# A change to a kernel

A Trainium2 kernel in Tile. Each change is traced through the code before it is run; then its result is given, and at the end why.

## The inputs

From the reference program:

~~~python
D_MODEL = 1024
BATCH = 1
SEQ = 512
DEPTH = 1
HEAD_DIM = 64
BLK = 128
RMS_EPS = 1e-6
NSA_HEADS = 8
NSA_KV_GROUPS = 2
NSA_CMP_LEN = 32
NSA_CMP_STRIDE = 16
NSA_CMP_HIDDEN = 256
NSA_SLC_LEN = 64
NSA_N_SEL = 16
NSA_WINDOW = 512
DIL_CONFIGS = ((128, 1), (512, 4), (2048, 16))
DIL_HEADS_PER_GROUP = 4
DIL_HEADS = DIL_HEADS_PER_GROUP * len(DIL_CONFIGS)
D_FF = ((8 * D_MODEL // 3 + 127) // 128) * 128
Q_NSA = NSA_HEADS * HEAD_DIM
KV_NSA = NSA_KV_GROUPS * HEAD_DIM
GATE_NSA = NSA_HEADS * 3
QKV_DIL = DIL_HEADS * HEAD_DIM
IN_DIM = Q_NSA + 6 * KV_NSA + GATE_NSA + 3 * QKV_DIL + 2 * D_MODEL
DIL_OUT = DIL_HEADS_PER_GROUP * HEAD_DIM
kernel_name = "hybrid_nsa_dilated_macaron_block"
_drawn_inputs = setup_inputs
def setup_inputs(seed: int = 0) -> dict:
    key = jax.random.key(seed)
    ks = iter(jax.random.split(key, 32))
    def w(shape, fan_in):
        return jax.random.normal(next(ks), (DEPTH,) + shape, jnp.float32) * fan_in ** -0.5
    def gain():
        return 1.0 + 0.01 * jax.random.normal(next(ks), (DEPTH, D_MODEL), jnp.float32)
    inp = {}
    inp["x"] = jax.random.normal(next(ks), (BATCH, SEQ, D_MODEL), jnp.float32)
    inp["ffn1_pre"] = gain()
    inp["ffn1_post"] = gain()
    inp["ffn1_w_gate"] = w((D_MODEL, D_FF), D_MODEL)
    inp["ffn1_w_up"] = w((D_MODEL, D_FF), D_MODEL)
    inp["ffn1_w_down"] = w((D_FF, D_MODEL), D_FF)
    inp["mix_pre"] = gain()
    inp["mix_post"] = gain()
    inp["w_in"] = w((D_MODEL, IN_DIM), D_MODEL)
    inp["nsa_pe_k"] = 0.1 * jax.random.normal(next(ks), (DEPTH, NSA_CMP_LEN, HEAD_DIM), jnp.float32)
    inp["nsa_w_ck1"] = w((NSA_CMP_LEN * HEAD_DIM, NSA_CMP_HIDDEN), NSA_CMP_LEN * HEAD_DIM)
    inp["nsa_w_ck2"] = w((NSA_CMP_HIDDEN, HEAD_DIM), NSA_CMP_HIDDEN)
    inp["nsa_pe_v"] = 0.1 * jax.random.normal(next(ks), (DEPTH, NSA_CMP_LEN, HEAD_DIM), jnp.float32)
    inp["nsa_w_cv1"] = w((NSA_CMP_LEN * HEAD_DIM, NSA_CMP_HIDDEN), NSA_CMP_LEN * HEAD_DIM)
    inp["nsa_w_cv2"] = w((NSA_CMP_HIDDEN, HEAD_DIM), NSA_CMP_HIDDEN)
    inp["w_nsa_o"] = w((Q_NSA, D_MODEL), Q_NSA)
    inp["w_dil_o"] = w((DIL_OUT, D_MODEL), DIL_OUT)
    inp["w_mix_out"] = w((D_MODEL, D_MODEL), D_MODEL)
    inp["ffn2_pre"] = gain()
    inp["ffn2_post"] = gain()
    inp["ffn2_w_gate"] = w((D_MODEL, D_FF), D_MODEL)
    inp["ffn2_w_up"] = w((D_MODEL, D_FF), D_MODEL)
    inp["ffn2_w_down"] = w((D_FF, D_MODEL), D_FF)
    return inp
def setup_inputs(seed=0):
    import zlib
    import numpy as np
    out = dict(_drawn_inputs(seed))
    spreads = {}
    factors = {'ffn1_pre': 6.258,
     'ffn1_post': 8.0,
     'mix_pre': 5.249,
     'mix_post': 47.695,
     'nsa_pe_k': 8.0,
     'ffn2_pre': 64.0,
     'ffn2_post': 64.0,
     'nsa_pe_v': 8.0}
    for name, (base, spread) in spreads.items():
        noise = np.random.default_rng([zlib.crc32(name.encode()), seed]).standard_normal(out[name].shape)
        drawn = base * np.exp(spread * noise) if base else spread * noise
        out[name] = __import__('jax').numpy.asarray(drawn.astype(out[name].dtype))
    for name, factor in factors.items():
        out[name] = (out[name] * factor).astype(out[name].dtype)
    return out
~~~

## The kernel

This version passes the check below. Parts that the changes do not touch are left out, as marked.

~~~python
from contextlib import ExitStack
import concourse.bass as bass
import concourse.tile as tile
from concourse import mybir
from concourse.masks import make_identity
F32 = mybir.dt.float32
F32R = mybir.dt.float32r
BF16 = mybir.dt.bfloat16
I32 = mybir.dt.int32
AF = mybir.ActivationFunctionType
OP = mybir.AluOpType
AX = mybir.AxisListType
PSUM = bass.MemoryType.PSUM
P = 128
D = 1024
S = 512
KT = D // P
NT = S // P
DFF = 2816
NF = DFF // P
MIX_TAIL = 8
BUSY = 19
RESET = 4
PLAIN = 2
AHEAD = 2
STAGED = 5
SHIFT = 48
KEEP = 4
X_TAGS = ("of", "of") + ("CB",) * 9
SUMS = [(p,) for p in range(11)] + [(11, 12)]
GATES_AHEAD = 4
LAG = 2
EPS = 1e-6
NCMP = 31
FILL = 1e36
FLOOR = 1e32
C_Q, C_KC, C_VC, C_KS, C_VS, C_KW, C_VW, C_G = 0, 512, 640, 768, 896, 1024, 1152, 1280
C_QD, C_KD, C_VD, C_GA = 1304, 2072, 2840, 3608
SLOTS = dict(x=8, Q=4, KA=4, KB=4, V=4, W=2, SP=11, PT=8, of=2, ring=3, CB=1, dm=1)
E_TAGS = ["Q"] * 4 + ["KA"] * 4 + ["KB"] * 4 + ["x"] * 8 + ["of"] * 2
LATER = 3
LATER_TAGS = ["KB"] * 4 + ["x"] * 4, ["KA"] * 2 + ["of"] * 2 + ["x"] * 4 + ["KB"] * 4 + ["x"] * 3 + ["SP"]
T_TAGS = ["SP"] * 11 + ["dm"]
SPLIT_TAGS = dict(X=["Q"] * 4 + ["KA"] * 2, O=["V"] * 4 + ["KA"] * 2 + ["KB"] * 4 + ["PT"] * 8 + ["W"] * 2 + ["CB", "ring"],
                  Y=["Q"] * 4 + ["KA"] * 2 + ["SP"] * 6)
HOLD_TAGS = ["SP"] * 8 + ["Q"] * 4
PS_BUFS = dict(S=3, T=2, V=1, F=2)
PS_TAGS = [t for t in PS_BUFS for _ in range(PS_BUFS[t])]
AFTER_FFN, AFTER_MIX = ("SS", "FF", "SS", "TT"), ("SS", "TT", "FF", "SV")
class Layer:
    def __init__(self, ctx, tc, a):
        self.tc, self.nc, self.a = tc, tc.nc, a
        self.pool = ctx.enter_context(tc.tile_pool(name="sb", bufs=1))
        self.psum = ctx.enter_context(tc.tile_pool(name="ps", bufs=1, space=PSUM))
        self.nps = 0
        self.half = []
        self.layout()
        self.consts()
    def layout(self):
        for tag, shape, bufs in (("mhalf", [P, 1], 1), ("mark", [P, 1], 1), ("gcol", [P, KT], 1), ("ssum", [P, NT], 1)):
            self.sbt(tag, shape, bufs=bufs)
        for tag in ("x", "V", "PT", "W", "ring", "CB", "Q", "KA", "KB", "of"):
            self.slot(tag)
        self.wide()
        self.raw_tile([2, D])
        self.sbt("tmp", [P, D], bufs=2)
        self.wpair([2 * S])
        self.x_pair(0)
        self.slot("SP")
        self.slot("dm")
    def x_pair(self, shift):
        t = self.sbt("xhl", [P, 2 * KT * S + SHIFT], F32R)
        t = t[:, shift:shift + 2 * KT * S].rearrange("p (m k c) -> p m k c", m=2, k=KT)
        return t[:, 0], t[:, 1]
    def wide(self, dt=F32):
        return self.pool.tile([P, 2 * S], dt, name="CP_s", tag="CP", bufs=2)
    def slot(self, tag, dt=F32, shape=(P, S)):
        if tag == "CP":
            if not self.half:
                t = self.wide(dt)
                self.half = [t[:, S:]]
                return t[:, :S]
            return self.half.pop()
        return self.pool.tile(list(shape), dt, name=tag + "_s", tag=tag, bufs=SLOTS[tag])
    def sbt(self, tag, shape, dt=F32, bufs=1):
        return self.pool.tile(list(shape), dt, name=tag + "_t", tag=tag, bufs=bufs)
    def bank(self, tag=None):
        if tag is None:
            tag = PS_TAGS[self.nps % 8]
            self.nps += 1
        return self.psum.tile([P, S], F32, name="pb_" + tag, tag="p" + tag, bufs=PS_BUFS[tag])
    def consts(self):
        nc, a = self.nc, self.a
        self.ident = self.sbt("ident", [P, P])
        make_identity(nc, self.ident)
        self.mhalf = self.sbt("mhalf", [P, 1])
        nc.vector.memset(self.mhalf, -0.5)
    def raw(self, src, shape):
        r = self.pool.tile([P] + list(shape), F32, name="raw", tag="raw", bufs=3)
        self.nc.sync.dma_start(r, src)
        return r
    def wpair(self, shape):
        n = 1
        for s in shape:
            n *= s
        out = []
        for tag in ("whi", "wlo"):
            w = self.pool.tile([P, 1024], F32R, name=tag, tag=tag, bufs=3)[:, :n]
            if len(shape) == 2:
                w = w.rearrange("p (a b) -> p a b", b=shape[1])
            out.append(w)
        return out
    def split(self, dsthi, dstlo, src):
        self.last_cast = self.nc.scalar.copy(dsthi, src).ins
        self.last_sub = self.nc.vector.tensor_sub(dstlo, src, dsthi.bitcast(F32)).ins
    def wslots(self, src, tag):
        out = [], []
        for h in range(2):
            w = [self.slot(tag, F32R).rearrange("p (k f) -> p k f", k=4) for _ in range(2)]
            self.split(w[0], w[1], src[:, 4 * h:4 * h + 4])
            for o, v in zip(out, w):
                o.extend(v[:, k] for k in range(4))
        return out
    def ktiles(self, w):
        return [[v[:, k] for k in range(KT)] for v in w]
    def wsplit(self, src, shape):
        hi, lo = self.wpair(shape)
        self.split(hi, lo, src)
        return hi, lo
    def mm3(self, out, lhi, llo, rhi, rlo, start, stop, skip=False):
        mm = self.nc.tensor.matmul
        mm(out, lhi, rhi, start=start, stop=False, skip_group_check=skip)
        mm(out, lhi, rlo, start=False, stop=False, skip_group_check=skip)
        self.last_mm = mm(out, llo, rhi, start=False, stop=stop, skip_group_check=skip).ins
    def meansq(self, src, n, f=1.0, scale=None):
        junk = self.sbt("junk", [P, S], BF16)
        s = self.sbt("ss", [P, 1], bufs=8)
        self.nc.scalar.activation(junk[:, :n], src, AF.Square, scale=f * D ** -0.5 if scale is None else scale, accum_out=s)
        return s
    def rstd(self, parts, f=1.0):
        nc = self.nc
        eps = f * f * EPS
        v = self.sbt("rs", [P, 1], bufs=4)
        if len(parts) == 2:
            nc.vector.tensor_scalar(v, parts[0], parts[1], eps, op0=OP.add, op1=OP.add)
        else:
            nc.vector.tensor_scalar(v, parts[0], eps, None, op0=OP.add)
        r = self.sbt("rs2", [P, 1], bufs=4)
        nc.gpsimd.tensor_tensor(out=r, in0=v, in1=self.mhalf, op=OP.pow)
        return r
    def gains(self, vecs):
        out = []
        for v in vecs:
            gs = [self.slot("CP") for _ in range(2)] if v is not None else None
            for h in range(2 if gs else 0):
                self.nc.sync.dma_start(gs[h], v[h * S:(h + 1) * S].partition_broadcast(P))
            out.append(gs)
        return out
    def row_spread(self, v, tags):
        nc = self.nc
        ones = self.sbt("ones", [1, P])
        nc.vector.memset(ones, 1.0)
        out = []
        for h in range(2):
            row = self.slot("SP")[0:1]
            nc.scalar.dma_start(row, v[h * S:(h + 1) * S].unsqueeze(0))
            b = self.bank(tags[h])
            nc.tensor.matmul(b, ones, row, start=True, stop=True)
            out.append(b)
        return out
    def new_xT(self, shift):
        self.xht, self.xlt = self.x_pair(shift)
        self.xh = [self.xht[:, k] for k in range(KT)]
        self.xl = [self.xlt[:, k] for k in range(KT)]
    def squares(self, t):
        return [self.meansq(x, S) for x in self.x[2 * t:2 * t + 2]]
    def norm_steps(self, t, pre, tags):
        nc = self.nc
        xn = self.sbt("tmp", [P, D], bufs=2)
        c = slice(t * P, (t + 1) * P)
        xh, xl = self.xht, self.xlt
        pt = {}
        def scale(h, r):
            hc = slice(h * S, (h + 1) * S)
            nc.vector.scalar_tensor_tensor(xn[:, hc], self.x[2 * t + h], r, pre[h], op0=OP.mult, op1=OP.mult)
        def transpose(h):
            pt[h] = self.bank(tags[h])
            for j in range(4):
                nc.tensor.transpose(pt[h][:, j * P:(j + 1) * P], xn[:, (4 * h + j) * P:(4 * h + j + 1) * P], self.ident)
        def cast(h):
            self.last_cast = nc.scalar.copy(xh[:, 4 * h:4 * h + 4, c], pt[h].rearrange("p (j c) -> p j c", j=4)).ins
        def rest(h):
            ks = slice(4 * h, 4 * h + 4)
            nc.vector.tensor_sub(xl[:, ks, c], pt[h].rearrange("p (j c) -> p j c", j=4), xh[:, ks, c].bitcast(F32))
        return scale, transpose, cast, rest
    def norm_T(self, t, pre, tags, sq=None):
        r = self.rstd(sq or self.squares(t))
        scale, transpose, cast, rest = self.norm_steps(t, pre, tags)
        for h in range(2):
            scale(h, r)
        def transposes():
            for h in range(2):
                transpose(h)
                cast(h)
                rest(h)
        return transposes
    def down(self, acts, wload, nk, tail, tags, post, finish):
        nc = self.nc
        gain = None
        self.pending = []
        ms0, y0 = [], []
        for d in range(2):
            banks = [self.bank(tag) for tag in ("STFV", "STFS")[d]]
            held = []
            def mm(t, k, w):
                c = slice(t * P, (t + 1) * P)
                hi, lo = acts[k]
                self.mm3(banks[t], hi[:, c], lo[:, c], w[0], w[1], k == 0, k == nk - 1)
            for k0 in range(0, nk, 2):
                src = wload(d, k0)
                if d == 1 and k0 >= nk - tail:
                    for j in range(2):
                        w = [self.slot(tags.pop(0), F32R) for _ in range(2)]
# ... lines 224 to 230 left out
            if d == 0:
                gain = post()
                for t in range(NT):
                    ms0.append(self.meansq(banks[t], S))
                    nc.vector.tensor_mul(banks[t], banks[t], gain[0][0])
                    y0.append(banks[t])
                continue
            for t in range(NT):
                for k, w in held:
                    mm(t, k, w)
                if t in (1, 2) and self.pending:
                    self.pending.pop(0)()
                r = self.rstd([ms0[t], self.meansq(banks[t], S)])
                y1 = self.slot("ring")
                nc.vector.tensor_mul(y1, banks[t], gain[0][1])
                for x, y in ((self.x[2 * t], y0[t]), (self.x[2 * t + 1], y1)):
                    nc.vector.scalar_tensor_tensor(x, y, r, x, op0=OP.mult, op1=OP.add)
                finish(t, gain[1])
    def ring_of(self, gu, wd, td, tiles, loaded):
        NP = NF // 2
        self.order = [((h, p, f), gu[h, p, f]) for p in range(NP) for f in range(2) for h in range(2)][loaded:]
        for name, w in (("B11", wd[0, 0]), ("T2", td[0]), ("T3", td[3]), ("T1", td[2]), ("B21", wd[1, 0]), ("B22", wd[1, 1]),
                        ("T4", td[1])):
            self.order += [((name, k), w[:, k:min(k + 2, NP)]) for k in range(0, NP, 2)]
        self.blocks_of = {}
        self.spare = []
        for t in tiles:
            for f in range(2):
                self.refill(t[:, f])
    def spares(self):
        for _ in range(2):
            self.spare.append(self.wide())
            self.refill(self.spare[-1])
    def refill(self, v):
        if self.order and not (len(self.order[0][0]) == 2 and any(v is u for u in self.spare)):
            key, src = self.order.pop(0)
            dst = v
            if len(key) == 2:
                dst = v[:, :src.shape[1] * S].rearrange("p (k d) -> p k d", d=S)
            self.last_refill = self.nc.sync.dma_start(dst, src).ins
            self.blocks_of[key] = v
    def raw_tile(self, shape):
        return self.pool.tile([P] + list(shape), F32, name="raw", tag="raw", bufs=3)
    def ffn(self, gu, wd, td, post, finish, xsrc, aside=None, opened=None):
        nc = self.nc
        NP = NF // 2
        later = LATER if opened else NP
        chains = {}
        def blk(p, h, f):
            return self.blocks_of[h, p, f]
        def view(w):
            return [w[:, n * S:(n + 1) * S].rearrange("p (k f) -> p k f", k=4) for n in range(2)]
        def entry(src, slots=False):
            if slots:
                hi, lo = [], []
                for n in range(2):
                    w = [self.slot("SP", F32R) for _ in range(2)]
                    self.split(w[0], w[1], src[:, n * S:(n + 1) * S])
                    for o, v in zip((hi, lo), w):
                        o.append(v.rearrange("p (k f) -> p k f", k=4))
                return hi, lo
            return [view(w) for w in self.wsplit(src, [D])]
        def mms(w, h, n, b, lo=0, hi=S):
            c = slice(lo, hi)
            for j in range(4):
                k = 4 * h + j
                self.mm3(b[:, c], w[0][n][:, j], w[1][n][:, j], self.xh[k][:, c], self.xl[k][:, c], k == 0, k == KT - 1)
        def weight_sums(p):
            put = nc.gpsimd.dma_start
            add = lambda dst, src: put(dst, src, accum_op=OP.add)
            part = lambda q, e, h: wd[e, h, :, q]
            new, one, two = p < NP, 0 <= p - 1 < NP, 0 <= p - 2
            if new:
                chains[p] = r = [self.slot("PT") for _ in range(2)]
                for e in range(2):
                    put(r[e], part(p, e, 1))
            if one:
                add(chains[p - 1][0], part(p - 1, 1, 1))
            if two:
                add(chains[p - 2][0], part(p - 2, 1, 0))
            if new:
                add(r[1], part(p, 0, 1))
                add(r[0], part(p, 0, 0))
            if one:
                put(td[0, :, p - 1], chains[p - 1][0])
            if two:
                put(td[1, :, p - 2], chains[p - 2][0])
            if new:
                for e in range(2):
                    put(td[2 + e, :, p], r[e])
        e_tags, t_tags = list(E_TAGS), list(T_TAGS)
        row = opened["row"] if opened else None
        E = []
        kept = {}
        def swiglu(dst, g, u, c):
            if row is not None:
                nc.vector.tensor_mul(g, g, row[:, c])
            nc.scalar.activation(dst, g, AF.Silu)
            nc.vector.tensor_mul(dst, dst, u)
        def sums(p, ev, od):
            h = slice(0, 256), slice(256, 512)
            x, y = self.slot(X_TAGS[p] if opened else "CB" if p < KEEP else "PT"), self.slot("ring")
            nc.vector.tensor_sub(x[:, h[0]], ev[:, h[1]], od[:, h[1]])
            nc.vector.tensor_sub(x[:, h[1]], ev[:, h[0]], ev[:, h[1]])
            nc.vector.tensor_sub(ev[:, h[1]], x[:, h[0]], ev[:, h[0]])
            nc.vector.tensor_add(y[:, 0:256], od[:, h[0]], ev[:, h[1]])
            with self.tc.issue_after(self.last_refill):
                nc.sync.dma_start(self.odram[p], od)
                if opened or p < KEEP:
                    nc.sync.dma_start(self.sxdram[p], x)
                else:
                    kept[p] = x
                nc.sync.dma_start(self.ydram[p // 2][:, h[p % 2]], y[:, 0:256])
            E.append(ev)
            if opened:
                sums_behind(ev[:, 0:1], p + 1)
        def split_even(p):
            if p < later:
                hi, lo = [self.slot(e_tags.pop(0), F32R) for _ in range(2)]
                self.split(hi, lo, E[p])
                E[p] = hi, lo
        def sums_behind(src, n):
            mark = self.sbt("mark", [P, 1])
            behind = nc.gpsimd.tensor_copy(mark, src).ins
            with self.tc.issue_after(behind):
                for q in SUMS[n]:
                    weight_sums(q)
        banks = dict(opened["banks"]) if opened else {}
        if opened:
            tops = opened["tops"]
            sums_behind(row[:, 0:1], 0)
        else:
            ents = []
            self.ring_of(gu, wd, td, [self.raw_tile([2, D]) for _ in range(3)], 0)
            for f in range(2):
                for h in range(2):
                    w = entry(blk(0, h, f), len(ents) == 3)
                    self.refill(blk(0, h, f))
                    ents.append(w)
                    for n in range(2):
                        if h == 0:
                            banks[f, n] = self.bank("TTFS"[2 * f + n])
                        mms(w, h, n, banks[f, n], 0, 2 * P)
                    if len(ents) in (2, 3) and self.pending:
                        self.pending.pop(0)()
            self.spares()
            self.nps = 7
            for f in range(2):
                for h in range(2):
                    for n in range(2):
                        mms(ents[2 * f + h], h, n, banks[f, n], 2 * P, S)
        def entered(p, h, f):
            w = entry(blk(p, h, f))
            self.last_w = w[0][1]
            self.refill(blk(p, h, f))
            return w
        for p in range(PLAIN):
            acts = []
            for f in range(2):
                key = 2 * p + f
                if p:
                    ws = [None if (key, 0) in banks and h == 0 else entered(p, h, f) for h in range(2)]
                    bs = [banks[key, n] if (key, n) in banks else self.bank() for n in range(2)]
                    for h in range(2):
                        for n in range(2):
                            if ws[h]:
                                mms(ws[h], h, n, bs[n])
                else:
                    bs = [banks[f, n] for n in range(2)]
                act = self.slot("W" if f else "ring")
                swiglu(act, bs[0], bs[1], slice(0, S))
                acts.append(act)
            sums(p, *acts)
            if p == 0 and not opened:
                tops = self.token_sums(t_tags)
            split_even(p)
        t4 = tops["T4"]
        for m in range(len(t4)):
            n = 4 // len(t4)
            c = slice(m * n, m * n + n), slice(256, 512)
            self.split(self.xht[:, c[0], c[1]], self.xlt[:, c[0], c[1]], t4[m])
        tops.update(T4=self.xop(0, 256), B11=self.xop(0, 0), B21=self.xop(4, 0), B22=self.xop(4, 256))
        def product(w, top, b, start):
            for n in range(2):
                for j in range(4):
                    self.mm3(b[:, n * 256:(n + 1) * 256], w[0][n][:, j], w[1][n][:, j], tops[top][0](j), tops[top][1](j),
                             start and n == 0 and j == 0, False, True)
        state = {}
        def prep(p, name):
            st = state.setdefault(p, {})
            if name == "P1":
                src = blk(p, 0, 0)
            elif name == "P2":
# ... lines 424 to 433 left out
                src = blk(p, 0, 1)
            elif name == "P4":
                src = blk(p, 1, 1)
            else:
                src = blk(p, 1, 0)
                nc.vector.tensor_sub(src, src, st["s"][1])
            st[name] = entry(src)
            if name == "P6":
                nc.vector.tensor_sub(blk(p, 0, 1), blk(p, 0, 0), blk(p, 0, 1))
                self.refill(blk(p, 0, 0))
            elif name in ("P7", "P4", "P3"):
                self.refill(src)
        def run(p, name):
            st = state[p]
            w = st.pop(name)
            bank, top = dict(P1="XB11", P2="YB21", P6="XT2", P5="ZT1", P7="XT3", P4="XT4", P3="ZB22")[name][0:1], \
                dict(P1="B11", P2="B21", P6="T2", P5="T1", P7="T3", P4="T4", P3="B22")[name]
            start = name in ("P1", "P2", "P5")
            if start:
                st[bank] = self.bank()
            with self.tc.issue_after(self.last_mm):
                if p == PLAIN and name == "P1":
                    for _ in range(RESET):
                        nc.tensor.matmul(st[bank][:, 0:256], self.last_w[:, 0], self.last_w[:, 2:4].rearrange("p k f -> p (k f)"), start=True, stop=True)
                product(w, top, st[bank], start)
        def finished(i, p, name):
            st = state[p]
            t0, t1 = slice(0, 256), slice(256, 512)
            if name in ("P1", "P6", "P7"):
                v = self.slot("V")
                nc.scalar.copy(v, st["X"])
                st[name + "c"] = v
            if name in ("P2", "P7") and "od" not in st:
                st["ev"] = self.slot(LATER_TAGS[0][p - later] if p >= later else "ring")
                st["od"] = self.slot("W")
            if name == "P2":
                v = st["P1c"]
                nc.vector.tensor_add(v, st["Y"], v)
                swiglu(st["ev"][:, t0], v[:, t0], v[:, t1], t0)
            elif name == "P7":
                nc.vector.tensor_add(v, st["Z"], v)
                swiglu(st["od"][:, t1], v[:, t0], v[:, t1], t1)
            elif name == "P4":
                b = st["X"]
                swiglu(st["od"][:, t0], b[:, t0], b[:, t1], t0)
            elif name == "P3":
                v = st["P6c"]
                nc.vector.tensor_add(v, st["Z"], v)
                swiglu(st["ev"][:, t1], v[:, t0], v[:, t1], t1)
                ev, od = st["ev"], st["od"]
                late.extend(((i + (5 if p == NP - 2 else 1), lambda: sums(p, ev, od)), (i + (5 if p == NP - 2 else 3), lambda: split_even(p))))
                del state[p]
        todo = [(PLAIN, "P1")]
        for p in range(PLAIN, NP):
            if p + 1 < NP:
                todo += [(p, n) for n in ("P2", "P6", "P5", "P7")] + [(p + 1, "P1"), (p, "P4"), (p, "P3")]
            else:
                todo += [(p, n) for n in ("P6", "P5", "P7", "P2", "P4", "P3")]
        done, first = 0, {}
        late = []
        def do_late(i):
            while late and late[0][0] <= i:
                with self.tc.issue_after(self.last_sub):
                    late.pop(0)[1]()
        for i, (p, name) in enumerate(todo):
            while done < len(todo) and done <= i + AHEAD:
                with self.tc.issue_after(self.last_sub) if done else ExitStack():
                    prep(*todo[done])
                done += 1
            do_late(i)
            run(p, name)
            if p == NP - 1 and name in ("P4", "P3"):
                k0 = 2 * len(first)
                r = self.blocks_of.pop(("B11", k0))
                with self.tc.issue_after(self.last_sub):
                    first[k0] = self.wsplit(r.rearrange("p (k d) -> p k d", d=S), [2, S])
                self.refill(r)
            finished(i, p, name)
        do_late(len(todo) + 3)
        self.ffn_down(first, E, later, kept, wd, td, post, finish, xsrc, aside, opened)
    def xop(self, k, c):
        return [lambda j, v=v: v[k + j][:, c:c + 256] for v in (self.xh, self.xl)]
    def keep_sum(self, tags, parts):
        out = [], []
        for t in parts:
            w = [self.slot(tags.pop(0), F32R).rearrange("p (j c) -> p j c", j=2) for _ in range(2)]
            self.split(w[0], w[1], t)
            for o, v in zip(out, w):
                o.append(v)
        return [lambda j, v=v: v[j // 2][:, j % 2] for v in out]
# ... lines 524 to 527 left out
        def diff(dst, a, b):
            part = lambda v, k: v[:, k[0]:k[0] + 4, k[1]].bitcast(F32)
            if isinstance(b, tuple):
                t = self.sbt("tmp", [P, 4, 256], bufs=2)
                nc.vector.tensor_sub(t, part(self.xlt, a), part(self.xlt, b))
                nc.vector.tensor_sub(dst, part(self.xht, a), part(self.xht, b))
            else:
                t = part(self.xlt, a)
                nc.vector.tensor_sub(dst, part(self.xht, a), b)
            nc.vector.tensor_add(dst, dst, t)
        def keep(name, t):
            out[name] = self.keep_sum(tags, [t[:, 0:2], t[:, 2:4]])
# ... lines 540 to 556 left out
        def diff(k, c, b):
            t = new()
            for j in range(4):
                nc.vector.scalar_tensor_tensor(t[j // 2][:, j % 2], xt[k + j][:, c], g[:, k + j:k + j + 1], b(j),
                                               op0=OP.mult, op1=OP.subtract)
            return t
        def less(a, b):
            t = new()
            for j in range(4):
                nc.vector.tensor_sub(t[j // 2][:, j % 2], a(j), b(j))
            return t
# ... lines 568 to 580 left out
    def ffn_down(self, first, E, later, kept, wd, td, post, finish, xsrc, aside, opened):
        nc = self.nc
        NP = NF // 2
        tags = {n: list(v) for n, v in SPLIT_TAGS.items()}
        xh, xl = self.x_pair(0)
# ... lines 586 to 588 left out
        def stage(n):
            for _ in range(n):
                if srcs:
                    nm, i = srcs.pop(0)
                    t = self.slot("SP")
                    d = {"X": self.sxdram, "O": self.odram, "Y": self.ydram}[nm][i]
                    c = slice(0, 256) if nm == "Y" and 2 * i + 1 == NP else slice(0, S)
                    nc.sync.dma_start(t[:, c], d[:, c])
                    staged[nm, i] = t, c
        def split_next(nm):
# ... lines 599 to 611 left out
            parts[nm].append((hi, lo))
        def product(a, wname, banks, start, stop, side=None, tail=0, keep=None, between=None, ahead=None):
            held = []
            def mm(t, k, w):
                hi, lo = a(k, t)
                self.mm3(banks[t], hi, lo, w[0], w[1], start and k == 0, stop and k == NP - 1, True)
            for k0 in range(0, NP, 2):
                m = min(2, NP - k0)
                r = self.blocks_of.pop((wname, k0), None)
                src = r is not None and r[:, :m * S].rearrange("p (k d) -> p k d", d=S)
                if keep and k0 + m > NP - tail:
                    for j in range(m):
                        w = [self.slot(keep.pop(0), F32R) for _ in range(2)]
                        self.split(w[0], w[1], src[:, j])
                        held.append((k0 + j, w))
                    self.refill(r)
                    if side:
                        side(k0 + m - 1)
                    continue
                if r is None:
                    hi, lo = first.pop(k0)
                else:
                    hi, lo = self.wsplit(src, [m, S])
                    self.refill(r)
                if ahead:
                    with self.tc.issue_after(self.last_sub):
                        ahead(k0)
                for j in range(m):
                    k = k0 + j
                    if k >= NP - tail:
                        held.append((k, (hi[:, j], lo[:, j])))
                    else:
                        for t in range(2):
                            mm(t, k, (hi[:, j], lo[:, j]))
                    if side:
                        side(k)
            for t in range(2):
                for n, (k, w) in enumerate(held):
                    mm(t, k, w)
                    if t and n == 2 and between:
                        between(1)
                if t == 0 and between:
                    between(0)
        def half(lst, off):
            return lambda k, t: [v[:, off + t * P:off + (t + 1) * P] for v in lst[k]]
        def quarter(k, t):
            o = (k % 2) * 256 + t * P
            return [v[:, o:o + P] for v in parts["Y"][k // 2]]
        e_tags = list(LATER_TAGS[1])
        def halves_of(k0):
            for k in range(max(later, k0 + 2), min(k0 + 4, NP)):
                hi, lo = [self.slot(e_tags.pop(0), F32R) for _ in range(2)]
                self.split(hi, lo, E[k])
                E[k] = hi, lo
# ... lines 666 to 693 left out
        def square(t, y):
            return self.meansq(y, S, 2.0, scale=opened["cols"][:, t:t + 1] if opened else None)
        def factor(t, parts):
            r = self.rstd(parts, 2.0)
            if opened:
                nc.vector.tensor_mul(r, r, opened["rs"][:, t:t + 1])
            return r
        def scaled(t, h, y):
            ms[t, h] = square(t, y)
            nc.vector.tensor_mul(y, y, gain[0][h])
        def update(t, ys, r=None):
            if r is None:
                r = factor(t, [ms[t, 0], ms[t, 1]])
            for h in range(2):
                x = self.x[2 * t + h]
                nc.vector.scalar_tensor_tensor(x, ys[h], r, x, op0=OP.mult, op1=OP.add)
# ... lines 710 to 714 left out
        def settle(k):
            if k == 3:
                scaled(1, 1, d[1])
                for t in range(2):
                    update(t, (a[t], d[t]))
            elif k == 5:
                for t in range(2):
                    finish(t, gain[1])
        def between(t):
            if t == 0:
                scaled(2, 0, c[0])
            if self.pending:
                self.pending.pop(0)()
# ... lines 728 to 734 left out
    def wcols(self, segs):
        w = self.a["w_in"][0]
        n = sum(s[1] for s in segs)
        r = self.pool.tile([P, KT, n], F32, name="raw", tag="raw", bufs=3)
        o = 0
        for c, m in segs:
            self.nc.sync.dma_start(r[:, :, o:o + m], w[:, c:c + m].rearrange("(k p) f -> p k f", p=P))
            o += m
        return r
    def proj_T(self, src, bank=None, part=None, w=None):
        if w is None:
            w = [[v[:, k] for k in range(KT)] for v in self.wsplit(src, [KT, P])]
        if bank is None:
            bank = self.bank("F")
        c = slice(*(part or (0, S)))
        for k in range(KT):
            self.mm3(bank[:, c], w[0][k], w[1][k], self.xh[k][:, c], self.xl[k][:, c], k == 0, k == KT - 1)
        return bank, w
# ... lines 753 to 765 left out
    def q_parts(self, b, perm):
        nc = self.nc
        q0, q1 = self.slot("Q", F32R), self.slot("Q", F32R)
        nc.scalar.mul(q0[0:64], perm(b[0:64]), 0.125)
        nc.scalar.mul(q1[64:128], perm(b[64:128]), 0.125)
        nc.vector.scalar_tensor_tensor(q0[64:128], perm(b[0:64]), 0.125, q0[0:64].bitcast(F32), op0=OP.mult, op1=OP.subtract)
        nc.vector.scalar_tensor_tensor(q1[0:64], perm(b[64:128]), 0.125, q1[64:128].bitcast(F32), op0=OP.mult, op1=OP.subtract)
        return q0, q1
    def scores(self, out, q, ka, kb, half, qc, kc):
        mm = self.nc.tensor.matmul
        mm(out, q[:, qc], ka[:, kc], start=True, stop=False)
        mm(out, q[:, qc], kb[half][:, kc], start=False, stop=True)
    def softmax_rows(self, p, s, w, st_m, st_d):
        nc = self.nc
        nc.vector.tensor_tensor_reduce(p, s, w, -1.0, FLOOR, OP.add, OP.min, st_m)
        nc.scalar.activation(p, p, AF.Exp, bias=st_m, scale=-1.0, accum_out=st_d)
# ... lines 782 to 795 left out
    def positions(self):
        nc = self.nc
        pe = self.slot("SP")
        nc.sync.dma_start(pe[0:16, 0:P], self.a["nsa_pe_k"][0].rearrange("(j r) d -> j (r d)", r=2))
        nc.sync.dma_start(pe[16:32, 0:P], self.a["nsa_pe_v"][0].rearrange("(j r) d -> j (r d)", r=2))
        b = self.bank("T")
        nc.tensor.transpose(b[:, 0:32], pe[0:32, 0:P], self.ident[0:32, 0:32])
        self.pe = self.sbt("pe", [P, 2, 16])
        nc.vector.tensor_copy(self.pe, b[:, 0:32].rearrange("p (a j) -> p a j", a=2))
    def block_rows(self, b):
        nc = self.nc
        kc = [self.slot("SP") for _ in range(2)]
        for g in range(2):
            rows = b[64 * g:64 * g + 64]
            nc.scalar.copy(kc[g][0:64], rows)
            nc.vector.tensor_copy(kc[g][64:128, 0:S - 1], rows[:, 1:S])
        return kc
# ... lines 813 to 828 left out
    def w_cmp(self, which):
        return self.a["nsa_w_ck1" if which == 0 else "nsa_w_cv1"][0].rearrange("(j p) n -> p j n", p=P)
    def hidden_early(self, which):
        r = self.raw(self.w_cmp(which)[:, 0:8], [8, 256])
        out = []
        for i in range(0, 8, 2):
            hi, lo = [self.slot("x", F32R).rearrange("p (j n) -> p j n", j=2) for _ in range(2)]
            self.split(hi, lo, r[:, i:i + 2])
            out.extend((hi[:, j], lo[:, j]) for j in range(2))
        return out
# ... lines 839 to 853 left out
    def gelu(self):
        nc = self.nc
        m = 2 * NCMP
        x, u1 = self.slot("SP")[0:m], self.slot("SP")[0:m]
        nc.scalar.copy(x, self.hid[64:64 + m])
        nc.vector.tensor_add(x, self.hid[0:m], x)
        nc.scalar.activation(u1, x, AF.Square)
        nc.vector.tensor_scalar(u1, u1, 0.044715, 1.0, op0=OP.mult, op1=OP.add)
        nc.vector.tensor_mul(u1, u1, x)
        nc.scalar.activation(u1, u1, AF.Tanh, scale=0.7978845608028654)
        nc.vector.scalar_tensor_tensor(u1, u1, 1.0, x, op0=OP.add, op1=OP.mult)
        return u1
# ... lines 866 to 902 left out
    def v_weights(self, n=280):
        nc = self.nc
        ws = []
        w = self.a["w_in"][0].rearrange("(k p) f -> p k f", p=P)
        for k0, nk in ((0, 3), (3, 3), (6, 2)):
            r = self.pool.tile([P, nk, n], F32, name="raw", tag="raw", bufs=3)
            o = 0
            for c, m in ((C_VS, P), (C_VW, P), (C_G, 24)):
                nc.sync.dma_start(r[:, :, o:o + m], w[:, k0:k0 + nk, c:c + m])
                o += m
            ws.append(self.wsplit(r, [nk, n]))
        return ws
    def v_nsa(self, ws, n=280):
        nc = self.nc
        self.vn = []
# ... lines 918 to 932 left out
    def gated(self, d, n, g):
        nc = self.nc
        nc.vector.tensor_scalar(d, d, 1e-30, None, op0=OP.max)
        nc.vector.reciprocal(d, d)
        nc.vector.tensor_mul(d, d, g)
# ... lines 938 to 968 left out
    PLACE = {3: (0, 0), 2: (1, 0), 0: (1, 384), 1: (2, 0)}
    TPLACE = {0: (0, 0), 1: (1, 0), 3: (1, 384), 2: (2, 0)}
    def hb_scores(self, q, ka, kb, half, w):
        st = self.sbt("st", [P, 2, NT], bufs=4)
# ... lines 973 to 1012 left out
    def hb_values(self, probs, br, half, out, first):
        for kk in range(NT):
            v = self.vn[kk][:, 2 * br + half].rearrange("p h d -> p (h d)")
            for pi, pp in enumerate(probs[kk]):
                self.nc.tensor.matmul(out[:, kk * P:S], v, pp, start=first and kk == 0 and pi == 0, stop=False,
                                      skip_group_check=True)
    def fold(self, dst, half, top, bot):
        nc = self.nc
        rows = slice(64 * half, 64 * half + 64)
        far, near = (bot, top) if half == 0 else (top, bot)
        nc.scalar.copy(dst[rows], far)
        nc.vector.tensor_add(dst[rows], near, dst[rows])
# ... lines 1025 to 1050 left out
        qs, cmps, ws, live = {}, {}, {}, {}
# ... lines 1052 to 1111 left out
    def merge_unit(self, u):
        if u % 2 == 0:
            self.mraw = self.wcols([(C_GA + u * P, 2 * P)])
        b, _ = self.proj_T(self.mraw[:, :, (u % 2) * P:(u % 2 + 1) * P])
        s = self.slot("ring")
        self.nc.scalar.copy(s, b)
        self.nc.sync.dma_start(self.gdram[u], s)
# ... lines 1119 to 1225 left out
        def keep(b, g, t):
            v = self.slot(vtags[4 * g + t], F32R).rearrange("p (n h d) -> p n h d", n=4, h=2)
            src = b.rearrange("p (n d) -> p n d", n=4)
            nc.scalar.copy(v[:, :, 0], src)
            nc.vector.tensor_sub(v[:, :, 1], src, v[:, :, 0].bitcast(F32))
            return v
        r = self.wcols([(C_VD, 256)])
        ws = [self.wsplit(r[:, 4 * u:4 * u + 4], [4, 256]) for u in range(2)]
# ... lines 1234 to 1242 left out
        banks = [self.bank(tag) for tag in "SSTT"]
# ... lines 1244 to 1255 left out
        def value(g, t, hh):
            return vt[g][t][:, hh].rearrange("p h d -> p (h d)")
# ... lines 1258 to 1328 left out
    def mixer(self, post, finish, sums):
# ... lines 1330 to 1335 left out
        def fill(n):
            def f():
                for _ in range(n):
                    u = next(units, None)
                    if u is not None:
                        self.merge_unit(u)
            return f
        count = [0]
        def fill_half():
            count[0] += 1
            if count[0] % 3 == 2:
                fill(1)()
# ... lines 1348 to 1355 left out
        def load_gates(d):
            if d < KT:
                gates.append([self.slot("KB" if d < 2 else "SP") for _ in range(2)])
                for g, u in zip(gates[d], (d, 8 + d)):
                    nc.sync.dma_start(g, self.gdram[u])
        for d in range(GATES_AHEAD):
            load_gates(d)
        for d in range(KT):
            if d % 2 == 0:
                r = self.pool.tile([P, 4, 256], F32, name="raw", tag="raw", bufs=3)
# ... lines 1366 to 1390 left out
        def wload(d, k0):
            if k0 % 4 == 0:
                raw["r"] = self.raw(wm[k0 * P:(k0 + 4) * P, d * S:(d + 1) * S].rearrange("(a p) d -> p a d", p=P), [4, S])
            return raw["r"][:, k0 % 4:k0 % 4 + 2]
        self.load_x(self.xdram)
        self.down(ys, wload, KT, MIX_TAIL, ["SP"] * 11 + ["CB"] + ["KB"] * 4, post, finish)
    def load_x(self, src):
        self.x = []
        for t in range(NT):
            for h in range(2):
                x = self.slot("x")
                self.nc.sync.dma_start(x, src[t * P:(t + 1) * P, h * S:(h + 1) * S])
                self.x.append(x)
    def opening(self, gu, wd, td):
        nc, a = self.nc, self.a
        ET = mybir.EngineType
# ... lines 1407 to 1409 left out
        self.new_xT(SHIFT)
        xh, xl = self.xh, self.xl
        def lw(eng, k, n):
            eng.dma_start(raw[k // 4][:, k % 4:k % 4 + n], a["w0"][k * P:(k + n) * P].rearrange("(n p) f -> p n f", p=P))
        lw(nc.scalar, 0, 1)
        for k in range(KT):
            nc.sync.dma_start(xt[k], a["xt"][k * P:(k + 1) * P])
            if k == 0:
# ... lines 1418 to 1421 left out
        def rows(t):
            xn.append(self.sbt("tmp", [P, D], bufs=2))
            nc.sync.dma_start(xn[t], a["x"][0][t * P:(t + 1) * P])
# ... lines 1425 to 1430 left out
        nc.gpsimd.memset(ones, 1.0)
        banks = [self.bank(t) for t in "TTFSFS"]
        rowb = self.bank("V")
        ss = self.sbt("ssum", [P, NT])
        rs = self.sbt("srt", [P, NT])
        cols = self.sbt("scol", [P, NT])
        with self.tc.manual_schedule(engines={ET.Activation, ET.DVE, ET.PE}):
            nc.scalar.mul(rs[:, 0:1], self.mhalf, self.mhalf)
            for i in range(BUSY):
                nc.tensor.transpose(rowb[:, (i % 4) * P:(i % 4 + 1) * P], self.ident, self.ident)
            w = None
            for k in range(KT):
                if k % 2 == 0:
                    w = [v.rearrange("p (j f) -> p j f", j=2) for v in self.wpair([2 * S])]
# ... lines 1445 to 1447 left out
                if k == 0:
                    nc.vector.tensor_copy(hi, src)
                nc.scalar.mul(xh[k], xt[k], g)
                if k:
                    nc.scalar.copy(hi, src)
                nc.vector.scalar_tensor_tensor(xl[k], xt[k], g, xh[k].bitcast(F32), op0=OP.mult, op1=OP.subtract)
                nc.vector.tensor_sub(lo, src, hi.bitcast(F32))
                if k % 2:
                    self.refill(raw[k // 4].rearrange("p (a b) s -> p a (b s)", a=2)[:, (k // 2) % 2])
                    if k < 4:
                        rows(2 + k // 2)
                for i, (l, r) in enumerate(((hi, xh[k]), (hi, xl[k]), (lo, xh[k]))):
                    for b in range(4):
                        c = slice(b * P, (b + 1) * P)
                        nc.tensor.matmul(banks[b], l[:, c], r, start=k == 0 and i == 0, stop=k == KT - 1 and i == 2)
            self.spares()
            def square(t):
                nc.scalar.activation(xn[t], xn[t], AF.Square, scale=D ** -0.5, accum_out=ss[:, t:t + 1])
# ... lines 1466 to 1468 left out
            for k in range(4):
                nc.scalar.mul(xt[k], xt[k], gcol[:, k:k + 1])
            next(sums)
            square(1)
            w = self.wsplit(third[:, 0], [D])
            self.refill(third[:, 0])
            next(sums)
            square(2)
            next(sums)
            square(3)
            nc.vector.tensor_scalar(ss, ss, EPS, None, op0=OP.add)
            nc.gpsimd.tensor_tensor(out=rs, in0=ss, in1=self.mhalf.to_broadcast([P, NT]), op=OP.pow)
            next(sums)
            diag = self.slot("W")
            for t in range(NT):
                nc.vector.tensor_scalar(diag[:, t * P:(t + 1) * P], self.ident, rs[:, t:t + 1], None, op0=OP.mult)
            nc.vector.tensor_scalar(cols, rs, 2.0 * D ** -0.5, None, op0=OP.mult)
            next(sums)
            for n in range(2):
                for k in range(4):
                    c = slice((4 * n + k) * P, (4 * n + k + 1) * P)
                    self.mm3(banks[4 + n], w[0][:, c], w[1][:, c], xh[k], xl[k], k == 0, False)
            nc.tensor.matmul(rowb, ones, diag, start=True, stop=True)
            row = self.slot("PT")
            nc.scalar.copy(row, rowb)
        self.pending = []
        self.nps = 0
        keys = [(f, n) for f in range(3) for n in range(2)]
        return dict(banks=dict(zip(keys, banks)), row=row, rs=rs, cols=cols, tops=tops)
    def run(self, out):
        nc, a = self.nc, self.a
        self.xdram = self.tc.dram_tile([S, D], F32, name="xdram")
        self.x2dram = self.tc.dram_tile([S, D], F32, name="x2dram")
        NP = NF // 2
        td = [self.tc.dram_tile([4, P, NP, S], F32, name=f"tdram{i}") for i in range(2)]
        self.odram = self.tc.dram_tile([NP, P, S], F32, name="odram")
        self.sxdram = self.tc.dram_tile([NP, P, S], F32, name="sxdram")
        self.ydram = self.tc.dram_tile([(NP + 1) // 2, P, S], F32, name="ydram")
        opened = self.opening(a["gu1"], a["d1"], td[0])
        def boundary(post, pre, store, tags=None, shift=0):
            def load():
                return self.gains((post, pre))
            def finish(t, gain):
                if store is not None:
                    for h in range(2):
                        nc.sync.dma_start(store[t * P:(t + 1) * P, h * S:(h + 1) * S], self.x[2 * t + h])
                if pre is not None:
                    if t == 0:
                        self.new_xT(shift)
                    self.pending.append(self.norm_T(t, gain, tags[t]))
            return load, finish
        self.ffn(a["gu1"], a["d1"], td[0],
                 *boundary(a["ffn1_post"][0], a["mix_pre"][0], self.xdram, AFTER_FFN), a["x"][0], self.distances, opened)
        self.mixer(*boundary(a["mix_post"][0], a["ffn2_pre"][0], self.x2dram, AFTER_MIX, SHIFT),
                   lambda m: [self.table_sums(a["d2"], td[1], b, m - b) for b in range(0, NP, 3)])
        self.ffn(a["gu2"], a["d2"], td[1],
                 *boundary(a["ffn2_post"][0], None, out), self.x2dram)
_INS = ['x', 'ffn1_post',
# ... lines 1527 to 1529 left out
def build(tc, *aps):
    with ExitStack() as ctx:
        layer = Layer(ctx, tc, dict(zip(_INS, aps)))
        layer.run(aps[len(_INS)][0])
def kernel(**inputs):
    import numpy as np
    import concourse.bacc as bacc
    from concourse.bass_utils import run_bass_kernel_spmd
    nc = bacc.Bacc("TRN2", target_bir_lowering=False, num_devices=1)
    arrays, args = {}, []
    inputs = dict(inputs)
    inputs["xt"] = np.asarray(inputs["x"])[0].T
    inputs["g0"] = np.asarray(inputs["ffn1_pre"])[0].reshape(KT, P).T
    pairs = {}
    for i in (1, 2):
        ws = [np.asarray(inputs[f"ffn{i}_w_{n}"])[0].reshape(2, 4, P, NF // 2, 2, P) for n in ("gate", "up")]
        pairs[i] = np.stack(ws, axis=0).transpose(1, 4, 5, 3, 0, 2, 6)
        inputs[f"gu{i}"] = pairs[i].reshape(2, NF // 2, 2, P, D)
        down = np.asarray(inputs[f"ffn{i}_w_down"])[0].reshape(NF // 2, 2, P, 2, S)
        inputs[f"d{i}"] = down.transpose(1, 3, 2, 0, 4)
    inputs["w0"] = pairs[1][:, 0].transpose(0, 4, 2, 1, 3, 5).reshape(D, S)
    for name in _INS:
        a = np.ascontiguousarray(inputs[name])
        arrays[f"in_{name}_dram"] = a
        args.append(nc.dram_tensor(f"in_{name}_dram", a.shape, mybir.dt.from_np(a.dtype), kind="ExternalInput").ap())
    args.append(nc.dram_tensor("out_0_dram", (1, S, D), F32, kind="ExternalOutput").ap())
    with tile.TileContext(nc) as tc:
        build(tc, *args)
    r = run_bass_kernel_spmd(nc, [arrays], core_ids=[0])
    return r.results[0]["out_0_dram"]
~~~

## The check

Each version is built for the chip and then run in the instruction-level simulator with its race detector on. The run must end, and the outputs must be finite and agree with the reference within bounds. A version can fail by a data race, a semaphore race, a deadlock, NaN or inf, wrong values, a read of memory that it has not written, or a refusal by the build. The simulator fills memory that was never written with NaN and refuses most reads of bytes that still belong to an earlier tile. Tile gives a tile its slot at its first write; tiles of one tag take their slots in the order in which the code first writes them, while other ready work may be reordered; a deadlock over slots is found when the kernel is built. The race detector takes semaphore waits and drains, with what follows from them, as order. Queue order serves between TensorE's matmuls and transposes, except in the row-tile case below; on another engine it does not order a compute instruction's write after an earlier compute instruction's read, whatever the distance. It also counts as data races, when nothing orders them, two engines on one PSUM bank and 32-partition quadrant, reads included; two matmuls from different row tiles of one tiling mode into one bank and quadrant; and two Pool instructions in which different Q7 cores both read or both write the same 16 partitions, the cores being counted from each operand's start partition. A wait on an engine's compute instruction covers its earlier compute instructions. Most reads of SBUF or PSUM bytes last written under another tensor's name are refused, padding included.

## Change 1, to the kernel above

~~~diff
--- before.py
+++ after.py
@@ -127,6 +127,9 @@
         hi, lo = self.wpair(shape)
         self.split(hi, lo, src)
         return hi, lo
+    def reset(self, b):
+        for _ in range(RESET):
+            self.nc.tensor.matmul(b[:, 0:256], self.last_w[:, 0], self.last_w[:, 2:4].rearrange("p k f -> p (k f)"), start=True, stop=True)
     def mm3(self, out, lhi, llo, rhi, rlo, start, stop, skip=False):
         mm = self.nc.tensor.matmul
         mm(out, lhi, rhi, start=start, stop=False, skip_group_check=skip)
@@ -295,6 +298,13 @@
             for j in range(4):
                 k = 4 * h + j
                 self.mm3(b[:, c], w[0][n][:, j], w[1][n][:, j], self.xh[k][:, c], self.xl[k][:, c], k == 0, k == KT - 1)
+        def mms2(w, h, n, b):
+            for j in range(4):
+                k = 4 * h + j
+                for m in range(2):
+                    c = slice(256 * m, 256 * m + 256)
+                    with self.tc.issue_after(self.last_mm):
+                        self.mm3(b[:, c], w[0][n][:, j], w[1][n][:, j], self.xh[k][:, c], self.xl[k][:, c], k == 0 and m == 0, k == KT - 1, True)
         def weight_sums(p):
             put = nc.gpsimd.dma_start
             add = lambda dst, src: put(dst, src, accum_op=OP.add)
@@ -394,7 +404,11 @@
                     for h in range(2):
                         for n in range(2):
                             if ws[h]:
-                                mms(ws[h], h, n, bs[n])
+                                if opened and f == 0 and n == 0:
+                                    for m in range(2):
+                                        banks[key + 1, m] = self.bank()
+                                    self.reset(banks[key + 1, 0])
+                                mms2(ws[h], h, n, bs[n])
                 else:
                     bs = [banks[f, n] for n in range(2)]
                 act = self.slot("W" if f else "ring")
@@ -452,9 +466,8 @@
             if start:
                 st[bank] = self.bank()
             with self.tc.issue_after(self.last_mm):
-                if p == PLAIN and name == "P1":
-                    for _ in range(RESET):
-                        nc.tensor.matmul(st[bank][:, 0:256], self.last_w[:, 0], self.last_w[:, 2:4].rearrange("p k f -> p (k f)"), start=True, stop=True)
+                if p == PLAIN and name == "P1" and not opened:
+                    self.reset(st[bank])
                 product(w, top, st[bank], start)
         def finished(i, p, name):
             st = state[p]
@@ -1487,7 +1500,7 @@
             for n in range(2):
                 for k in range(4):
                     c = slice((4 * n + k) * P, (4 * n + k + 1) * P)
-                    self.mm3(banks[4 + n], w[0][:, c], w[1][:, c], xh[k], xl[k], k == 0, False)
+                    self.mm3(banks[4 + n], w[0][:, c], w[1][:, c], xh[k], xl[k], k == 0, False, True)
             nc.tensor.matmul(rowb, ones, diag, start=True, stop=True)
             row = self.slot("PT")
             nc.scalar.copy(row, rowb)
~~~

### Trace

1. The hunks, in the diff's order.
   - `reset(b)`: a new method with RESET=4 matmuls into columns 0:256 of `b`, each `start=True`, reading `self.last_w`.
   - `mms2`: a new form of `mms` that runs each k as two 256-column halves, `start` only at `k == 0 and m == 0`, group check skipped, each `mm3` under `issue_after(self.last_mm)`.
   - PLAIN loop, p=1: calls `mms2`. For `opened and f == 0 and n == 0` it first stores two new banks as `banks[key + 1, m]` and resets the first.
   - `run`: the reset before `P1` of p=PLAIN now happens only when not opened.
   - `opening`: the six-bank prelude's `mm3` for `banks[4 + n]` gets `skip=True`.

2. `reset` operands. `entered` sets `self.last_w = w[0][1]`, the hi part of one half, shape [P, 4, 128], F32R. `last_w[:, 0]` is [P, 128] and `last_w[:, 2:4]` flattens to [P, 256]. The output is b[:, 0:256], 128 partitions in one bank. In the opened p=1, f=0 trip, the list `ws` is built before the loops and calls `entered(1, 1, 0)`, so `last_w` exists and was written by `split`. For the second ffn, `last_w` is set at p=1 before `run`. Shapes and sources hold.

3. Does `mms2` break accumulation by starting only half a bank? Take a fresh bank with h=0. At k=0, m=0 the first matmul has start=True over columns 0:256. The Trainium skill's PSUM page says such a matmul clears the bits of the whole 2 KiB bank on the quadrants written. At k=0, m=1 start is False, the bits of 256:512 are clear, so hi·rhi overwrites and the two following matmuls add. At k=3, m=1 everything adds. At k=7 `stop=True` arrives on both halves, and by the same page stop changes nothing in the data.

   Could m=1 be placed before m=0's start? `issue_after(self.last_mm)` ties each half behind the previous `mm3`, whose last matmul overlaps its own first two in the same columns. That order stands on PE.

4. Banks (2, 0) and (2, 1), first ffn. `keys = [(f, n) for f in range(3) ...]` with `"TTFSFS"` gives (2,0)=F and (2,1)=S. The opening ran k=0..3 at full 512 columns with start at k == 0. All bits are set. With h=1, `mms2` runs k=4..7, start False everywhere, adding in both halves. `skip=True` in the opening and in `mms2` agree with each other. These two banks are right.

5. The new banks, trip p=1, f=0, key=2. `ws[0]` is None because (2, 0) is in `banks` and h is 0. `ws[1]` is entered. The inner test therefore fires once, at h=1, n=0: `banks[3, 0] = self.bank()` and `banks[3, 1] = self.bank()`. `self.nps = 0` after the opening, so both get tag S (PS_TAGS begins S, S, S). PS_BUFS gives S three slots; the opening wrote two. (3,0) first writes the third and (3,1) takes the slot of (1,1), whose tile is last read by `swiglu` at p=0. No cycle over slots: (1,1) is done before p=1.

6. Who else reads `banks`? The next trip, p=1, f=1, key=3, begins with the unchanged line
   `ws = [None if (key, 0) in banks and h == 0 else entered(p, h, f) for h in range(2)]`.
   Before the change (3, 0) was not in `banks` and both halves were entered. Now (3, 0) was stored in the preceding trip. Does the test still mean "the first half is already summed"? For key 2 it did, since the opening ran k=0..3. For key 3 nothing did: only the four junk matmuls of `reset` touched (3, 0), and nothing touched (3, 1).
   - h=0: `ws[0]` is None, so `entered(1, 0, 1)` is not called and `if ws[h]` skips k=0..3 for both n.
   - h=1: `mms2` runs k=4..7. `start` is `k == 0 and m == 0`, False at every call.

7. What the two banks then hold.
   - (3, 0), columns 0:256: the reset product `last_w[:, 0]`ᵀ · `last_w[:, 2:4]` plus the k=4..7 sum. Columns 256:512: the last reset start left the bits clear, so the first matmul overwrites, leaving only k=4..7.
   - (3, 1): never started. Its bits were set by the matmuls of (1, 1), so under the written-bit rule k=4..7 is added onto the up-projection of key 1.
   - In both, 512 of the 1024 contraction rows are missing.

   `swiglu(act, bs[0], bs[1], ...)` turns these into the odd half of pair p=1, and `sums(1, ...)` spreads it into `odram`, `sxdram` and `ydram`. Gate and up of 128 of the 2816 hidden units are therefore wrong for all 512 tokens. The values are finite: the slot of (1,1) held finite sums, and the reset operands are weights.

8. Does the skipped `entered` stop the build sooner? It also skips `self.refill(blk(1, 0, 1))`, so one ring block stays occupied. `ring_of` over three raw tiles gives 6 blocks, and `spares` adds 2; 7 keep moving. Per pair p≥2 the printed `prep` lines refill in P6, P7, P4 and P3, four refills for four blocks, so loading falls one block behind and the next pair is still present. At the last pair, P4 and P3 pop ("B11", 0) and ("B11", 2); by then all four blocks of p=10 were refilled, leaving at least five non-spare blocks for table entries. Both are present. Parts of `prep` and the order of products in `ffn_down` are left out, so a missing key there is not shown by the printed lines.

9. Could the accumulate onto (3, 1) count as a refused read of another tile's bytes? The matmul does take in bytes written as (1, 1). Nothing states that the simulator treats an accumulate as such a read; it is stated that it follows the written-bits, which yields a finite sum. `skip_group_check=True` in `mms2` also takes the simulator's group check off these calls. This remains a second possibility.

10. Remaining places. Second ffn: `opened` is None and `banks` holds only keys (0, n) and (1, n), so keys 2 and 3 enter both halves, start properly at k=0, and `run` keeps its reset. `self.last_mm` was set earlier. For the opened ffn, dropping the reset in `run` removes only junk that `product` with start overwrote. No engine besides PE writes the new banks before `swiglu`, whose reads depend on the matmuls.

11. Weighing. The fault of step 6 holds on every schedule: the dictionary test now skips half of key 3 and leaves both banks without a start. The likely first sight of it is a finite output off the reference. The block's size, 128 hidden units behind a post gain near 8, should exceed the bound. A refusal of the accumulate in (3, 1) is the runner-up. The forecast is wrong values.

Verdict before the run: it gives wrong values (chance of passing: 4 in 100).

### Result

The version read memory that it had not written, or went out of bounds.

~~~text
RuntimeError: Attempt to read data for psum tensor pb_S_460 (id: 9) accessed memory that's potentially conflicting with
  - pb_S_137 (line 91, 
~~~

## Trying a fix

Step 6 found the fault and step 9 its form: `pb_S_460` is likely (3, 1), accumulated without a start in the slot of `pb_S_137`, likely (1, 1). The message is cut after "line 91". Only key 2 has a pre-summed first half, so the skip must be confined to `f == 0`.

~~~diff
--- before.py
+++ after.py
@@ -400,5 +400,5 @@
                 key = 2 * p + f
                 if p:
-                    ws = [None if (key, 0) in banks and h == 0 else entered(p, h, f) for h in range(2)]
+                    ws = [None if opened and f == 0 and h == 0 else entered(p, h, f) for h in range(2)]
                     bs = [banks[key, n] if (key, n) in banks else self.bank() for n in range(2)]
                     for h in range(2):
~~~

Key 3 again enters both halves and refills its block. Its first matmul in each bank has start set, which clears the whole bank's bits, so columns 256:512 are overwritten before anything adds, as `product` already relies on. The early bank (3, 0) is kept, and its junk is overwritten. The remaining risk is the new order of issue: a slot cycle or a group check behind left-out lines. No printed line shows either, so a pass is likely. Chance of passing: 88 in 100.

The patched version passed the check.

The pass confirms that confining the skip to `opened and f == 0 and h == 0` is enough. Which banks the two tensor names denote stays an inference, and the patched version was not run on a chip. The patch cures the fault and gives up no part of the change. The membership test that remains, in the `bs` line, rightly only picks up stored banks. The run proves no hunk alone.

## Why change 1 failed

The deciding rule is the check's: most reads of SBUF or PSUM bytes last written under another tensor's name are refused. By the Trainium skill's PSUM page a matmul without start adds where the written-bit is set, so there it takes in the old bytes, and the simulator refused that as such a read. Before the change, key 3 was absent from `banks`, so `mms` began at k=0 with start over all 512 columns.

A chip would be harmed too: half the contraction is missing and an old sum is added (not run).

The trace in hindsight. Steps 6 and 7 reached the cause. Step 9 lost the forecast: "Nothing states that the simulator treats an accumulate as such a read". The check states that "Most reads of SBUF or PSUM bytes last written under another tensor's name are refused", and step 7 had already put the old sum into the addition. The refusal comes at that matmul, before any output is compared, so it should have ranked above wrong values.

Step 8 takes its six blocks from a `ring_of` over three raw tiles. The only printed call of that form is in the `else` branch, which the opened ffn never takes; the opening's own call is left out, so the printed lines do not settle that count. The lost refill it noted is real and goes away in the patched version, as does the missing half in (3, 0), which would have given wrong values by itself.

To carry over. When a change stores an entry early in a dictionary whose membership also means "work already done", run the next trip's test with it. If a matmul group thereby loses its start, ask whose bytes the first addition reads before forecasting wrong values.
